# A change to a kernel

A Trainium2 kernel in Tile. Each change is traced through the code before it is run; then its result is given, and at the end why.

## The inputs

From the reference program:

~~~python
D_MODEL = 1024
BATCH = 1
SEQ = 2048
DEPTH = 1
GRID_W = 64
CTX_LEN = 256
D_MIX = D_MODEL
D_ATTN = D_MIX // 2
D_POOL = D_MIX - D_ATTN
MLA_HEADS = 4
QK_NOPE_DIM = 128
QK_ROPE_DIM = 64
QK_HEAD_DIM = QK_NOPE_DIM + QK_ROPE_DIM
V_HEAD_DIM = D_ATTN // MLA_HEADS
Q_LORA_RANK = 256
KV_LORA_RANK = 128
ROPE_AXIS_DIM = QK_ROPE_DIM // 2
ROPE_BASE = 10000.0
POOL_WINDOWS = (2, 4, 8, 16)
POOL_GROUPS = len(POOL_WINDOWS)
POOL_GROUP_DIM = D_POOL // POOL_GROUPS
Q_BLOCK = 128
NORM_EPS = 1e-6
OFF_CQ = 0
OFF_CKV = OFF_CQ + Q_LORA_RANK
OFF_KR = OFF_CKV + KV_LORA_RANK
OFF_GA = OFF_KR + QK_ROPE_DIM
OFF_PIN = OFF_GA + D_ATTN
OFF_GP = OFF_PIN + D_POOL
D_IN_PROJ = OFF_GP + D_POOL
kernel_name = "hymba_mla_pool_adaln_prefix"
_drawn_inputs = setup_inputs
def setup_inputs(seed: int = 0) -> dict:
    key = jax.random.key(seed)
    ks = jax.random.split(key, 20)
    f32 = jnp.float32
    nrm = lambda k, shape, s: jax.random.normal(k, shape, f32) * s
    return {
        "x": nrm(ks[0], (BATCH, SEQ, D_MODEL), 1.0),
        "c": nrm(ks[1], (BATCH, D_MODEL), 1.0),
        "ctx": nrm(ks[2], (BATCH, CTX_LEN, D_MODEL), 1.0),
        "c_ctx": nrm(ks[3], (D_MODEL,), 1.0),
        "w_mod": nrm(ks[4], (DEPTH, D_MODEL, 3 * D_MODEL), 0.5 * D_MODEL ** -0.5),
        "b_mod": nrm(ks[5], (DEPTH, 3 * D_MODEL), 0.02),
        "norm_g": 1.0 + nrm(ks[6], (DEPTH, D_MODEL), 0.1),
        "w_in": nrm(ks[7], (DEPTH, D_MODEL, D_IN_PROJ), D_MODEL ** -0.5),
        "q_lora_g": 1.0 + nrm(ks[8], (DEPTH, Q_LORA_RANK), 0.1),
        "w_uq": nrm(ks[9], (DEPTH, Q_LORA_RANK, MLA_HEADS * QK_HEAD_DIM), Q_LORA_RANK ** -0.5),
        "kv_lora_g": 1.0 + nrm(ks[10], (DEPTH, KV_LORA_RANK), 0.1),
        "w_ukv": nrm(ks[11], (DEPTH, KV_LORA_RANK, MLA_HEADS * (QK_NOPE_DIM + V_HEAD_DIM)), KV_LORA_RANK ** -0.5),
        "q_norm_g": 1.0 + nrm(ks[12], (DEPTH, QK_HEAD_DIM), 0.1),
        "k_norm_g": 1.0 + nrm(ks[13], (DEPTH, QK_HEAD_DIM), 0.1),
        "w_pool": nrm(ks[14], (DEPTH, POOL_GROUPS, POOL_GROUP_DIM, POOL_GROUP_DIM), POOL_GROUP_DIM ** -0.5),
        "pool_scale": 1.0 + nrm(ks[15], (DEPTH, D_POOL), 0.1),
        "w_out": nrm(ks[16], (DEPTH, D_MIX, D_MODEL), D_MIX ** -0.5),
    }
def setup_inputs(seed=0):
    import zlib
    import numpy as np
    out = dict(_drawn_inputs(seed))
    spreads = {}
    factors = {'ctx': 8.0,
     'c_ctx': 8.0,
     'b_mod': 5.518,
     'norm_g': 2.944,
     'q_lora_g': 8.0,
     'w_uq': 4.885,
     'kv_lora_g': 8.0,
     'q_norm_g': 8.0,
     'k_norm_g': 8.0,
     'pool_scale': 4.402}
    for name, (base, spread) in spreads.items():
        noise = np.random.default_rng([zlib.crc32(name.encode()), seed]).standard_normal(out[name].shape)
        drawn = base * np.exp(spread * noise) if base else spread * noise
        out[name] = __import__('jax').numpy.asarray(drawn.astype(out[name].dtype))
    for name, factor in factors.items():
        out[name] = (out[name] * factor).astype(out[name].dtype)
    return out
~~~

## The kernel

This version passes the check below. Parts that the changes do not touch are left out, as marked.

~~~python
from contextlib import ExitStack
import concourse.bass as bass
import concourse.tile as tile
from concourse import mybir
from concourse.masks import make_identity
from concourse._compat import with_exitstack
F32 = mybir.dt.float32
F32R = mybir.dt.float32r
F16 = mybir.dt.float16
AF = mybir.ActivationFunctionType
ALU = mybir.AluOpType
AX = mybir.AxisListType
S, L, D = 2048, 256, 1024
KT = D // 128
H = 4
DN, DR, DV = 128, 64, 128
DQK = DN + DR
QR = 256
NTOK = 448
HB = 256
NKEY = L + S
NJ = NKEY // 128
EPS = 1e-6
SCALE = DQK ** -0.5
KW = 1536
QKG, VG, PG = 2.0 ** 11, 2.0 ** 12, 15.0
LN2 = 0.6931471805599453
BUFS = {"W": 5, "B": 8, "M": 6, "T": 10, "U": 5}
STARTUP = "X0 N0 L0 K0 X1 A0 N1 B0 L1 C0 A1 D0 L2 E0 B1 K1 L3 G0 A2 E1 G1 C1 D1 B2 C2 A3 B3 E2 K2 F0 G2 R0 C3 K3 D2 E3 R1 R2 D3 G3 R3"
KPS = (8, 4, 0, 3)
LO_POOL = ((1, 0), (1, 1))
WLO_POOL = (0, 3)
TOK_ORDER = [(hf, k) for hf in (0, 1, "c", 2, 3, 4, 5, 6, 7) for k in range(2)]
TOK_STEPS = (0, 1, 5, 9, 14, 18, 27, 29, 30, 42, 48, 52, 55, 58, 63, 69, 72, 76)
AT = (0, 0, 2, 4, 6)
X_AT = {0: "c", 11: 2}
PROD_AT = {"c": (6, 2), 2: (16, 1), 4: (35, 3), 6: (54, 1)}
GATE_AT = (25, 3)
TW_AT = (3, 2)
KV_AT = 79
Q_AT = 87
ATT_AT = 88
ATT_N = 2
ATT_MAX = 18
LAG = 28
LAG_END, LAG_LAST = 28, 22
K_PF = (3, 5)
WO_AT = (1, 3, 5, 7, 11, 12, 13, 14)
BR_AT = 15
CHUNKS = ((0, 512), (512, 512), (1024, 512), (1536, 512), (2048, 256))
G_A, G_PIN, G_P = 448, 960, 1472
@with_exitstack
def tile_hybrid_block(ctx: ExitStack, tc: tile.TileContext, x, c, cx, c_ctx, w_mod, b_mod, norm_g,
                      w_in, q_lora_g, w_uq, kv_lora_g, w_ukv, q_norm_g, k_norm_g, w_pool,
                      pool_scale, w_out, rope_t, edge_t, out):
    nc = tc.nc
    x, cx, out = x[0], cx[0], out[0]
    w_mod, w_in, w_uq, w_ukv, w_pool, w_out = (w[0] for w in (w_mod, w_in, w_uq, w_ukv, w_pool, w_out))
    b_mod, norm_g, q_lora_g, kv_lora_g = b_mod[0], norm_g[0], q_lora_g[0], kv_lora_g[0]
    q_norm_g, k_norm_g, pool_scale, c = q_norm_g[0], k_norm_g[0], pool_scale[0], c[0]
    cst = ctx.enter_context(tc.tile_pool(name="cst", bufs=1))
    sb = ctx.enter_context(tc.tile_pool(name="sb", bufs=1))
    sm = ctx.enter_context(tc.tile_pool(name="sm", bufs=3))
    ps = ctx.enter_context(tc.tile_pool(name="ps", bufs=1, space=bass.MemoryType.PSUM))
    dr = ctx.enter_context(tc.tile_pool(name="dr", bufs=1, space=bass.MemoryType.DRAM))
    PBUFS = {"A": 5, "X": 2, "O": 1}
    uid = [0]
    def nm(s):
        uid[0] += 1
        return f"{s}{uid[0]}"
    def st(tag, shape, dt=F32):
        return sb.tile([128] + list(shape), dt, tag=tag, bufs=BUFS[tag], name=nm(tag))
    def pt(tag, shape=(512,), dt=F32):
        return ps.tile([128, *shape], dt, tag=tag, bufs=PBUFS[tag], name=nm("p" + tag))
    def small(n, tag):
        return sm.tile([128, n], F32, tag=tag, name=nm(tag))
    def split(src, hi, lo, eng=None):
        a = nc.scalar.activation(out=hi, in_=src, func=AF.Copy)
        (eng or nc.vector).tensor_tensor(out=lo, in0=src, in1=hi if hi.dtype == F16 else hi.bitcast(F32),
                                         op=ALU.subtract)
        return a.ins
    def rsqrt_mean(ssq, n, k, tag, gain=1.0):
        t = small(k, tag + "m")
        nc.vector.tensor_scalar(out=t, in0=ssq, scalar1=1.0 / (n * gain * gain), scalar2=EPS / (gain * gain),
                                op0=ALU.mult, op1=ALU.add)
        r = small(k, tag + "r")
        nc.gpsimd.tensor_tensor(out=r, in0=t, in1=nhalf[:, :k], op=ALU.pow)
        return r
    kd = dr.tile([H, 128, 3, NKEY], F16, name="kd")
    vd = dr.tile([128, NJ, 2, 128], F16, name="vd")
    qd = dr.tile([128, H * 4, 512, 2], F16, name="qd")
    qrd = dr.tile([128, 2 * 4, 512, 2], F16, name="qrd")
    gad = dr.tile([H, 128, S], F32, name="gad")
    brd = dr.tile([2, H, 128, S], F32, name="brd")
    gated = dr.tile([D], F32, name="gated")
    rvd = dr.tile([16, 512], F32, name="rvd")
    wd = dr.tile([12, 128, 2, KT, 128], F16, name="wd")
    ident = cst.tile([128, 128], F32, name="ident")
    make_identity(nc, ident)
    ident16 = cst.tile([128, 128], F16, name="ident16")
    nc.vector.tensor_copy(out=ident16, in_=ident)
    nhalf = cst.tile([128, 8], F32, name="nhalf")
    nc.vector.memset(nhalf, -0.5)
    junk = cst.tile([128, D], mybir.dt.bfloat16, name="junk")
    ones = cst.tile([128, 1], F32, name="ones")
    nc.vector.memset(ones, 1.0)
    ones2 = cst.tile([128, 128], F32, name="ones2")
    nc.vector.memset(ones2, 1.0)
    ssw = cst.tile([128, 20], F32, name="ssw")
    scl = cst.tile([128, 16], F32, name="scl")
    unscl = cst.tile([128, 14], F32, name="unscl")
    acs, shs = cst.tile([128, KT, 2], F32, name="acs"), cst.tile([128, KT, 2], F32, name="shs")
    queue = []
    def order(a, b, why):
        tc.add_manual_dep(b, a.name, mybir.DependencyInfo(mybir.DependencyClass.NoSync, mybir.DependencyReason.DATA),
                          reason=why)
    def load(out, in_):
        d = nc.sync.dma_start(out=out, in_=in_)
        if queue:
            if queue[-1] is not None:
                order(queue[-1], d.ins, "order of the first loads")
            queue.append(d.ins)
    queue.append(None)
    def to_cols(vecs, name):
        rows = st("T", [128])
        n = 0
        for v in vecs:
            k = v.shape[0] // 128
            load(out=rows[n:n + k, :], in_=v.rearrange("(a b) -> a b", b=128))
            n += k
        p = pt("X")
        nc.tensor.transpose(p[:, :n], rows[0:n, :], ident[0:n, 0:n])
        col = cst.tile([128, n], F32, name=name)
        nc.vector.tensor_copy(out=col, in_=p[:, :n])
        return col
    ccol = to_cols((c, c_ctx), "ccol")
    sc = cst.tile([128, 16], F32, name="sc")
    nc.scalar.activation(out=sc, in_=ccol, func=AF.Silu)
    half_src = {"c": (cx, 0)}
    for i in range(8):
        half_src[i] = (x, i * HB)
    xt = {}
    def load_x(hf):
        src, t0 = half_src[hf]
        t = st("B", [2, D])
        xt[hf] = t
        for k in range(2):
            load(out=t[:, k], in_=src[t0 + k * 128:t0 + (k + 1) * 128, :])
            ssq = small(1, "xs")
            nc.scalar.activation(out=junk, in_=t[:, k], func=AF.Square, accum_out=ssq)
            r = rsqrt_mean(ssq, D, 1, "x")
            nc.vector.tensor_scalar(out=t[:, k], in0=t[:, k], scalar1=r, scalar2=None, op0=ALU.mult)
    FORDER = [(f, g) for g in range(H) for f in (G_PIN, G_P, G_A)]
    wq = []
    def load_w(n):
        if n >= 24:
            w = st("B", [2, KT, 128], F16)
            nc.sync.dma_start(out=w, in_=wd[n % 12])
            wq.append(w)
            return
        f, g = FORDER[n % 12]
        raw = st("M", [KT, 128])
        load(out=raw, in_=w_in[:, f + g * 128:f + (g + 1) * 128].rearrange("(k p) n -> p k n", p=128))
        if n >= 12:
            w = st("B", [2, KT, 128], F16)
            split16(raw, w[:, 0], w[:, 1], scl[:, n - 12:n - 11])
            nc.sync.dma_start(out=wd[n - 12], in_=w)
        else:
            w = st("B", [2, KT, 128], F32R)
            split(raw, w[:, 0], w[:, 1])
            square(raw, n)
        wq.append(w)
    def scale_of(c, cols, bound=1.0):
        p = pt("X")
        nc.tensor.matmul(p[:, 0:cols.stop - cols.start], lhsT=ones2, rhs=ssw[:, cols], start=True, stop=True)
        t = small(1, "sca")
        nc.vector.reduce_sum(t, p[:, 0:cols.stop - cols.start], axis=AX.X)
        nc.vector.tensor_scalar(out=t, in0=t, scalar1=bound * 2.0 ** -30, scalar2=1e-30, op0=ALU.mult, op1=ALU.add)
        nc.gpsimd.tensor_tensor(out=scl[:, c:c + 1], in0=t, in1=nhalf[:, 0:1], op=ALU.pow)
    def unscale(c, a, b):
        nc.vector.tensor_tensor(out=unscl[:, c:c + 1], in0=scl[:, a:a + 1], in1=scl[:, b:b + 1], op=ALU.mult)
        nc.vector.reciprocal(out=unscl[:, c:c + 1], in_=unscl[:, c:c + 1])
    def split16(src, hi, lo, scale):
        nc.scalar.activation(out=hi, in_=src, func=AF.Copy, scale=scale)
        nc.vector.scalar_tensor_tensor(out=lo, in0=src, scalar=scale, in1=hi, op0=ALU.mult, op1=ALU.subtract)
    def square(src, c, scale=1.0):
        n = 1
        for k in src.shape[1:]:
            n *= k
        o = junk[:, 0:n]
        if len(src.shape) == 3:
            o = o.rearrange("p (a b) -> p a b", a=src.shape[1])
        nc.scalar.activation(out=o, in_=src, func=AF.Square, scale=scale, accum_out=ssw[:, c:c + 1])
    def feature_scales():
        p = pt("X")
        nc.tensor.matmul(p[:, 0:12], lhsT=ones2, rhs=ssw[:, 0:12], start=True, stop=True)
        t = cst.tile([128, 12], F32, name="fsc")
        nc.vector.tensor_scalar(out=t, in0=p[:, 0:12], scalar1=2.0 ** -30, scalar2=1e-30, op0=ALU.mult, op1=ALU.add)
        nc.gpsimd.tensor_tensor(out=scl[:, 0:12], in0=t, in1=nhalf[:, 0:1].broadcast_to([128, 12]), op=ALU.pow)
        nc.vector.tensor_scalar(out=unscl[:, 0:12], in0=scl[:, 0:12], scalar1=scl[:, 13:14], scalar2=None, op0=ALU.mult)
        nc.vector.reciprocal(out=unscl[:, 0:12], in_=unscl[:, 0:12])
    def mod_scale(si):
        for i, v in enumerate((ac, shc)):
            square(v[:, :, si], 16 + 2 * si + i, (32.0, 1.0)[i])
        scale_of(13 + si, slice(16 + 2 * si, 18 + 2 * si), 2.0)
        for o, v in ((acs, ac), (shs, shc)):
            nc.vector.tensor_scalar(out=o[:, :, si], in0=v[:, :, si], scalar1=scl[:, 13 + si:14 + si], scalar2=None,
                                    op0=ALU.mult)
    wt16 = []
# ... lines 210 to 229 left out
    def load_wtok(kk):
        raw = st("M", [2, NTOK])
        load(out=raw, in_=w_in[kk * 256:(kk + 1) * 256, 0:NTOK].rearrange("(k p) n -> p k n", p=128))
        k0 = kk % 2 * 2
        split(raw, wtok[0][kk // 2][:, k0:k0 + 2, :], wtok[1][kk // 2][:, k0:k0 + 2, :],
              nc.gpsimd if kk in WLO_POOL else None)
    scv = sc.rearrange("p (s k) -> p k s", k=KT)
    modc = cst.tile([128, 4, 4, 2], F32, name="modc")
    ac, shc = cst.tile([128, KT, 2], F32, name="ac"), cst.tile([128, KT, 2], F32, name="shc")
# ... lines 239 to 243 left out
    def produce(t, hf, k2):
# ... lines 245 to 248 left out
        for kk in range(2):
            for k in range(2):
                kt = k2 * 2 + kk
                nc.tensor.transpose(pv[:, kk, k * 128:(k + 1) * 128], t[:, k, kt * 128:(kt + 1) * 128], ident)
        h = st("T", [2, HB])
        for kk in range(2):
            kt = k2 * 2 + kk
            g_, s_ = (acs, shs) if hi.dtype == F16 else (ac, shc)
            nc.scalar.activation(out=h[:, kk, :], in_=pv[:, kk, :], func=AF.Identity,
                                 scale=g_[:, kt, si:si + 1], bias=s_[:, kt, si:si + 1])
        split(h, hi[:, k2 * 2:k2 * 2 + 2, :], lo[:, k2 * 2:k2 * 2 + 2, :], nc.gpsimd if (hf, k2) in LO_POOL else None)
    def tok_mm(p, hf, k, kts):
        hi, lo = hT[hf]
        c0 = QR if hf == "c" else 0
        for kt in kts:
            if hi.dtype == F16:
                wh, wl = (wt16[0][:, i, kt, c0:NTOK] for i in range(2))
            else:
                wh, wl = (w[kt // 4][:, kt % 4, c0:NTOK] for w in wtok)
            for n, (a, b) in enumerate(((hi, wh), (hi, wl), (lo, wh))):
                nc.tensor.matmul(p[:, c0:NTOK], lhsT=a[:, kt, k * 128:(k + 1) * 128], rhs=b,
                                 start=(kt == 0 and n == 0), stop=(kt == KT - 1 and n == 2))
    tokp = {}
    wms, accs = {}, {}
# ... lines 273 to 301 left out
    def mod_cols(b, s, mcv):
        sl = slice(2 * b, 2 * b + 2)
        nc.vector.tensor_tensor(out=modc[:, b, :, s], in0=mcv, in1=modc[:, b, :, s], op=ALU.add)
        nc.vector.scalar_tensor_tensor(out=ac[:, sl, s], in0=modc[:, b, 0:2, s], scalar=1.0, in1=normc[:, sl],
                                       op0=ALU.add, op1=ALU.mult)
        nc.vector.tensor_copy(out=shc[:, sl, s], in_=modc[:, b, 2:4, s])
    def mod_sum(b):
# ... lines 309 to 311 left out
        if k0:
            mp = pt("O")
            for k in range(k0):
                nc.tensor.matmul(mp[0:2, :], lhsT=scv[:, k, :], rhs=wm[k // 2][:, k % 2, :], start=(k == 0),
                                 stop=(k == k0 - 1))
            mrow = st("T", [512])
            nc.scalar.copy(out=mrow[0:2, :], in_=mp[0:2, :])
        for i in range(4):
            if k0:
                nc.tensor.matmul(mcv[:, i, :], lhsT=mrow[0:2, i * 128:(i + 1) * 128], rhs=ident[0:2, 0:2],
                                 start=True, stop=(k0 == KT))
            if k0 < KT:
                nc.tensor.matmul(mcv[:, i, 0:1], lhsT=accs[b][:, i * 128:(i + 1) * 128], rhs=ones,
                                 start=(k0 == 0), stop=True)
        for i, o in ((0, 8), (1, 0)):
# ... lines 327 to 335 left out
    def ctx_cols():
        for b in range(4):
            if KPS[b] < KT:
                mc = pt("X")
                for i in range(4):
                    nc.tensor.matmul(mc[:, i:i + 1], lhsT=accx[b // 2][:, b % 2, i * 128:(i + 1) * 128], rhs=ones,
                                     start=True, stop=True)
                mod_cols(b, 1, mc[:, 0:4])
            yield
    def vec_cols(n):
        nonlocal normc, bmc, qlc, kvlc, psc, qkc
        if n:
            col = to_cols((q_lora_g, kv_lora_g, q_norm_g[0:128], k_norm_g[0:128], pool_scale), "col2")
            qlc, kvlc, qkc, psc = col[:, 0:2], col[:, 2:3], col[:, 3:5], col[:, 5:9]
        else:
            col = to_cols((norm_g, b_mod[0:2 * D]), "col")
            normc, bmc = col[:, 0:8], col[:, 8:24]
    def first_tok(b, hf):
        for k in range(2):
            if b == 0:
                tokp[hf, k] = pt("A")
            tok_mm(tokp[hf, k], hf, k, (2 * b, 2 * b + 1))
# ... lines 358 to 382 left out
    act = {"L": mod_load, "X": load_x, "N": vec_cols, "K": load_wtok, "F": load_w, "R": load_rest,
           "A": lambda b: KPS[b] < KT and mod_sums(b), "B": mod_sum,
           "C": lambda b: produce(xt[0], 0, b), "E": lambda b: produce(xt[1], 1, b),
           "D": lambda b: first_tok(b, 0), "G": lambda b: first_tok(b, 1)}
# ... lines 387 to 390 left out
    edge = cst.tile([128, 4, 16], F32, name="edge")
    nc.sync.dma_start(out=edge, in_=edge_t.partition_broadcast(128))
    gr = cst.tile([128, 2, 2, DR], F32, name="gr")
# ... lines 394 to 406 left out
    gmx = cst.tile([128, 2, 4], F32, name="gmx")
    nc.vector.tensor_reduce(out=gmx, in_=gpm.rearrange("p s (a b) -> p s a b", a=4), op=ALU.max, axis=AX.X)
    gm = cst.tile([128, 8], F32, name="gm")
# ... lines 410 to 420 left out
    gqk = cst.tile([128, 1], F32, name="gqk")
# ... lines 422 to 424 left out
    def prod(hf):
        if hf not in xt:
            load_x(hf)
        t = xt.pop(hf)
        hw = st("B", [2, KT, HB], F16)
        hT[hf] = (hw[:, 0], hw[:, 1])
        for k2 in range(KT // 2):
            produce(t, hf, k2)
            yield
    def tok(hf, k):
        is_c = hf == "c"
        c0 = QR if is_c else 0
        j = k if is_c else 2 + hf * 2 + k
        n16 = j - 2
# ... lines 439 to 444 left out
        if hT[hf][0].dtype == F16:
            nc.scalar.activation(out=u[:, c0:NTOK], in_=p[:, c0:NTOK], func=AF.Copy,
                                 scale=unscl[:, 12 + is_c:13 + is_c])
        else:
            nc.scalar.copy(out=u[:, c0:NTOK], in_=p[:, c0:NTOK])
        yield
        if not is_c:
            cs = st("U", [2, DR])
            nc.sync.dma_start(out=cs, in_=rope_t[hf * 2 + k])
# ... lines 454 to 457 left out
        for i, (a, b) in enumerate(((0, 256), (256, 384), (384, 448))):
            if i or not is_c:
                nc.scalar.activation(out=junk[:, a:b], in_=u[:, a:b], func=AF.Square, accum_out=ssq[:, i:i + 1])
        rkv = rsqrt_mean(ssq[:, 1:2], 128, 1, "kv")
        nc.vector.tensor_scalar(out=u[:, 256:384], in0=u[:, 256:384], scalar1=rkv, scalar2=None, op0=ALU.mult)
        kr = sm.tile([128, DR], F32, tag="krp", bufs=2, name=nm("kr"))
        if is_c:
            nc.gpsimd.tensor_tensor(out=kr, in0=u[:, 384:448], in1=kg, op=ALU.mult)
        else:
            rq = rsqrt_mean(ssq[:, 0:1], QR, 1, "cq")
            nc.vector.tensor_scalar(out=u[:, 0:256], in0=u[:, 0:256], scalar1=rq, scalar2=None, op0=ALU.mult)
            kr2 = sm.tile([128, DR], F32, tag="krq", bufs=2, name=nm("kr2"))
# ... lines 470 to 476 left out
        yield
        first = 2 if is_c else 0
        tp = pt("X")
        for i in range(first, 3):
            nc.tensor.transpose(tp[:, i * 128:(i + 1) * 128], u[:, i * 128:(i + 1) * 128], ident)
        lh, ll = st("T", [3, 128], F32R), st("T", [3, 128], F32R)
        tv = tp[:, 0:384].rearrange("p (i n) -> p i n", i=3)
        split(tv[:, first:], lh[:, first:], ll[:, first:])
        yield
        vp = st("T", [2, 128], F16)
# ... lines 487 to 491 left out
        for n, (a, w) in enumerate(((lh, 0), (lh, 1), (ll, 0))):
            nc.tensor.matmul(kp, lhsT=a[:, 2, :], rhs=uk[w], start=(n == 0), stop=(n == 2))
        k4 = kp.rearrange("p (h n) -> p h n", h=H)
        sk = small(H, "sk")
# ... lines 496 to 506 left out
        ksl = slice(j * 128, (j + 1) * 128)
        if not is_c:
            qs = st("M", [H, DQK])
            qsf = qs.rearrange("p h n -> p (h n)")
            sqq = small(H, "sq")
            for b in range(2):
                qp = pt("A")
                n = 0
                for i in range(2):
                    for a, w in ((lh, 0), (lh, 1), (ll, 0)):
                        nc.tensor.matmul(qp[:, 0:384], lhsT=a[:, i, :], rhs=uq[w][:, i, b * 384:(b + 1) * 384],
                                         start=(n == 0), stop=(n == 5))
                        n += 1
# ... lines 520 to 537 left out
        for h in range(H):
            nc.tensor.transpose(tp[:, h * 128:(h + 1) * 128], kn[:, h, :], ident)
        kh, kl = st("T", [H, 128], F16), st("T", [H, 128], F16)
        khf, klf = kh.rearrange("p h n -> p (h n)"), kl.rearrange("p h n -> p (h n)")
# ... lines 542 to 546 left out
        for h in range(H):
            nc.tensor.transpose(tk[:, h], krp[:, h].rearrange("p c d -> p (c d)"), ident16)
        rk3 = st("U", [H, 128], F16)
        nc.vector.tensor_copy(out=rk3, in_=tk)
# ... lines 551 to 554 left out
        for h in range(H):
            nc.tensor.transpose(tp[:, h * 128:(h + 1) * 128], qs[:, h, 0:DN], ident)
        qo = st("T", [512, 2], F16)
        split(tp, qo[:, :, 0], qo[:, :, 1])
# ... lines 559 to 561 left out
        for i in range(2):
            nc.tensor.transpose(tp[:, i * 128:(i + 1) * 128],
                                m1[:, 2 * i:2 * i + 2, :].rearrange("p h n -> p (h n)"), ident)
        qro = st("U", [256, 2], F16)
# ... lines 566 to 568 left out
    pinc = cst.tile([128, H, 16], F32, name="pinc")
    nc.vector.memset(pinc, 0.0)
    gpc = cst.tile([128, H, 8], F32, name="gpc")
    nc.vector.memset(gpc, 0.0)
    def feat_mm(n, halves, got):
# ... lines 574 to 579 left out
        for i, hf in enumerate(halves):
            hi, lo = hT[hf]
            m = 0
            for kt in range(KT):
                for a, b in ((0, hi), (0, lo), (1, hi)):
                    nc.tensor.matmul(p[:, i * HB:(i + 1) * HB], lhsT=w[:, a, kt, :], rhs=b[:, kt, :],
                                     start=(m == 0), stop=(m == 23))
                    m += 1
# ... lines 588 to 590 left out
    def feat(b):
# ... lines 592 to 597 left out
        for g in range(H):
# ... lines 599 to 632 left out
            nc.scalar.activation(out=gp[:, 8:520], in_=got.pop(), func=AF.Silu, scale=un[1])
            if not last:
                nc.gpsimd.tensor_copy(out=gpc[:, g, :], in_=gp[:, 512:520])
            yield
# ... lines 637 to 641 left out
            while n0 < e:
                n1 = e if e - n0 <= 512 else n0 + 260
                pp = pt("O")
                for n, (w, r) in enumerate(((wph, ph), (wph, pl), (wpl, ph))):
                    nc.tensor.matmul(pp[:, 0:n1 - n0], lhsT=w[:, g, :], rhs=r[:, n0:n1],
                                     start=(n == 0), stop=(n == 2))
                bo = st("T", [512])
# ... lines 649 to 653 left out
    def gate_row():
# ... lines 655 to 668 left out
        for n in range(2):
            p = pt("X")
            nc.tensor.matmul(p[0:1, :], lhsT=ones, rhs=acc[:, n * 512:(n + 1) * 512], start=True, stop=True)
            nc.vector.tensor_tensor(out=g[0:1, n * 512:(n + 1) * 512], in0=p[0:1, :],
                                    in1=bm[0:1, n * 512:(n + 1) * 512], op=ALU.add)
        nc.sync.dma_start(out=gated.unsqueeze(0), in_=g[0:1, :])
    def iter_call(f, *a):
        f(*a)
        yield
    def run(*gens):
        for g in gens:
            for _ in g:
                pass
# ... lines 682 to 703 left out
    K, V, qop = {}, [], {}
    def load_k(h, tiles=(0, 1)):
        for i in tiles:
            n = min(KW, NKEY - i * KW)
            t = st("B", [3, n], F16)
            nc.sync.dma_start(out=t, in_=kd[h, :, :, i * KW:i * KW + n])
            K.setdefault(h, []).append(t)
    wuv = []
    def load_v():
        t = st("B", [NJ, 2, 128], F16)
        nc.sync.dma_start(out=t, in_=vd)
        V.append(t)
        raw, w = st("T", [512]), st("M", [2, 512], F32R)
        nc.sync.dma_start(out=raw.rearrange("p (h n) -> p h n", h=H),
                          in_=w_ukv.rearrange("p (h t n) -> p t h n", h=H, t=2)[:, 1])
        nc.vector.tensor_scalar(out=raw, in0=raw, scalar1=kvlc, scalar2=1.0 / VG, op0=ALU.mult, op1=ALU.mult)
        split(raw, w[:, 0], w[:, 1])
        wuv.append(w)
    def load_q(blk):
        h, qb = blk
        t = st("M", [2, 512, 2], F16)
        r0 = (h % 2) * 64
        nc.sync.dma_start(out=t[:, 0], in_=qd[:, h * 4 + qb])
        for r in (0, 64):
            nc.sync.dma_start(out=t[r:r + 64, 1], in_=qrd[r0:r0 + 64, h // 2 * 4 + qb])
        qop[blk] = t.rearrange("p a (s i x) c -> p a c s i x", s=2, i=2)
    tbuf, pbuf = [], []
    blocks = [(h, qb) for h in range(H) for qb in range(4)]
    NP = 2 * len(blocks)
    TP, RS = {}, {}
    def flat(t):
        return t.rearrange("p a b c d -> p (a b c d)")
    def ksegs(c0, w):
        segs = []
        while w:
            i, o = divmod(c0, KW)
            n = min(w, KW - o)
            segs.append((i, o, n))
            c0, w = c0 + n, w - n
        return segs
    def scores(p, i):
        blk = blocks[p // 2]
        kt, q = K[blk[0]], qop[blk]
        if i == 0:
            if p < 2:
# ... lines 749 to 751 left out
        sp = []
        for n, (c0, w) in enumerate(CHUNKS):
            b = pt("A" if n < 4 else "X")
            s0 = 0
            for ki, o, sn in ksegs(c0, w):
                for m, (a, c, kc) in enumerate(((0, 0, 0), (0, 0, 1), (0, 1, 0), (1, 0, 2), (1, 1, 2))):
                    nc.tensor.matmul(b[:, s0:s0 + sn], lhsT=q[:, a, c, p % 2, i], rhs=kt[ki][:, kc, o:o + sn],
                                     start=(m == 0), stop=(m == 4))
                s0 += sn
# ... lines 761 to 768 left out
        if p == NP - 1:
            for n, (c0, w) in enumerate(CHUNKS):
                nc.scalar.activation(out=flat(TP[p])[:, i * NKEY + c0:i * NKEY + c0 + w], in_=sp[n][:, :w], func=AF.Exp,
                                     bias=ng, scale=escale, accum_out=rs[:, n:n + 1])
            RS.setdefault(p // 2, []).append(rs)
            yield
            return
        for n, (c0, w) in enumerate(CHUNKS):
            e = st("T", [512])
            nc.scalar.activation(out=e[:, :w], in_=sp[n][:, :w], func=AF.Exp, bias=ng, scale=escale,
                                 accum_out=rs[:, n:n + 1])
            j0, j1 = c0 // 128, (c0 + w) // 128
            nc.vector.transpose(TP[p][:, :, i, j0:j1, :].rearrange("p q j b -> p j q b"),
                                e[:, :w].rearrange("p (j q b) -> p j q b", q=4, b=32))
        RS.setdefault(p // 2, []).append(rs)
        yield
    PT, pool_last, pv_done = {}, [], []
    def shuffle(p):
        src = TP.pop(p)
        if p < 3:
            pbuf.append(st("W", [4, 2, NJ, 32]))
        dst = pbuf[p % 3]
        for iq in range(4):
            for jq in range(4):
                last = nc.sync.dma_start(out=dst[32 * jq:32 * jq + 32, iq], in_=src[32 * iq:32 * iq + 32, jq])
        PT[p] = dst
        return last.ins
    O = {}
    def pv_mm(p, o, j2, t):
        for jj in range(2):
            j = 2 * j2 + jj
            for m, (a, c) in enumerate(((0, 0), (1, 0), (0, 1))):
                i = nc.tensor.matmul(o, lhsT=V[0][:, j, a], rhs=t[:, c, jj], start=(j == 0 and m == 0),
                                     stop=(j == NJ - 1 and m == 2))
        pv_done.append(i.ins)
    def out_bank(p):
        if p // 2 not in O:
            O[p // 2] = pt("OX"[p // 2 % 2])
        return O[p // 2][:, (p % 2) * 256:(p % 2) * 256 + 256]
    def pv_last(p):
        o = out_bank(p)
        e = flat(TP.pop(p))
        for j2 in range(NJ // 2):
            b = pt("A")
            bv = b.rearrange("p (j q i b) -> p j q i b", j=2, q=4, i=2)
            for jj in range(2):
                for i in range(2):
                    j0 = i * NKEY + (2 * j2 + jj) * 128
                    nc.tensor.transpose(bv[:, jj, :, i, :], e[:, j0:j0 + 128], ident)
            t = st("M", [2, 2, 8, 32], F16)
            tail.append(split(b.rearrange("p (j x b) -> p j x b", j=2, x=8), t[:, 0], t[:, 1]))
            pv_mm(p, o, j2, t)
            yield
    def pv(p):
# ... lines 823 to 825 left out
        def halves(j2):
            t = st("M", [2, 2, 8, 32], F16)
            s2 = src[:, :, 2 * j2:2 * j2 + 2, :].rearrange("p x j b -> p j x b")
            a = nc.scalar.activation(out=t[:, 0], in_=s2, func=AF.Copy)
            if p == NP - 2:
                tail.append(a.ins)
            eng = nc.vector if j2 == 4 or (p == NP - 2 and j2 % 2) else nc.gpsimd
            lo = eng.tensor_tensor(out=t[:, 1], in0=s2, in1=t[:, 0], op=ALU.subtract)
            if eng is nc.gpsimd:
                pool_last.append(lo.ins)
            ts.append(t)
        for j2 in range(NJ // 2):
            if j2 == 0:
                halves(0)
                halves(1)
            if j2 + 2 < NJ // 2:
                halves(j2 + 2)
            t = ts.pop(0)
            pv_mm(p, o, j2, t)
            yield
    def norm(n):
        h, qb = blocks[n]
        s4 = small(4, "s4")
        for i in range(4):
            nc.vector.reduce_sum(s4[:, i:i + 1], RS[n][i], axis=AX.X)
        nc.vector.reciprocal(out=s4, in_=s4)
        b = pt("XO"[n % 2])
        nc.tensor.transpose(b[0:4, 0:128], s4, ident)
        rr = sm.tile([4, 128], F32, tag="rr", bufs=2, name=nm("rr"))
        nc.vector.tensor_copy(out=rr, in_=b[0:4, 0:128])
        nc.sync.dma_start(out=rvd[n].rearrange("(s n i r) -> s i n r", s=2, n=4, i=2)[0],
                          in_=rr[0:2].rearrange("i (n r) -> i n r", n=4))
        nc.sync.dma_start(out=rvd[n].rearrange("(s n i r) -> s i n r", s=2, n=4, i=2)[1],
                          in_=rr[2:4].rearrange("i (n r) -> i n r", n=4))
        rb = st("T", [512])
        nc.sync.dma_start(out=rb, in_=rvd[n].partition_broadcast(128))
        ga = st("T", [512])
        nc.sync.dma_start(out=ga, in_=gad[h, :, qb * 512:(qb + 1) * 512])
        return ga, rb
    def gate_norm(ga, rb):
        m = nc.gpsimd.tensor_tensor(out=ga.rearrange("p (r n) -> p r n", n=16),
                                    in0=ga.rearrange("p (r n) -> p r n", n=16),
                                    in1=rb.rearrange("p (n r) -> p r n", n=16), op=ALU.mult)
        order(pool_last[-1], m.ins, "the halves come first")
        return ga
    def latents(n):
        o = O.pop(n)
        ol = [st("T", [512], F32R) for _ in range(2)]
        split(o, *ol)
        return ol, o
    def finish(n, ol, gau):
        h, qb = blocks[n]
        ol, b = ol
        for m, (a, c) in enumerate(((0, 0), (1, 0), (0, 1))):
            i = nc.tensor.matmul(b, lhsT=wuv[0][:, a, h * 128:(h + 1) * 128], rhs=ol[c], start=(m == 0), stop=(m == 2))
            order(pv_done[-1], i.ins, "products of the next block come first")
        br = st("T", [512])
        nc.vector.tensor_tensor(out=br.rearrange("p (r n) -> p r n", n=16),
                                in0=b.rearrange("p (n r) -> p r n", n=16),
                                in1=gau.rearrange("p (r n) -> p r n", n=16), op=ALU.mult)
        nc.sync.dma_start(out=brd[0, h, :, qb * 512:(qb + 1) * 512], in_=br)
    wo, wraw, tail, sums_made = {}, {}, [], []
    def load_wo(a, b):
        raw = st("B", [4, 512])
        nc.sync.dma_start(out=raw, in_=w_out[a * 512:(a + 1) * 512, b * 512:(b + 1) * 512]
                          .rearrange("(k p) n -> p k n", p=128))
        wraw[a, b] = raw
    def wo_pair(key, raw, tag, engs=(None, None)):
        if tag == "W":
            w = st("W", [2, 4, 512], F32R)
            wo[key] = (w[:, 0], w[:, 1])
        else:
            wo[key] = (st("B", [4, 512], F32R), st("B", [4, 512], F32R))
        hi, lo = wo[key]
        for k, eng in zip((0, 2), engs):
            a = nc.scalar.activation(out=hi[:, k:k + 2], in_=raw[:, k:k + 2], func=AF.Copy)
            order(tail[-1], a.ins, "the last block of attention comes first")
            (eng or nc.vector).tensor_tensor(out=lo[:, k:k + 2], in0=raw[:, k:k + 2], in1=hi[:, k:k + 2].bitcast(F32),
                                    op=ALU.subtract)
            yield
    def out_weights():
        for a, b in ((0, 0), (0, 1), (1, 0), (1, 1)):
            yield from wo_pair(f"B{a}{b}", wraw[a, b], "W", (nc.gpsimd, nc.gpsimd) if a == 0 else (None, None))
    def wo_sums():
        def wo_sum(out, a, b, op):
            for k in (0, 2):
                i = nc.vector.tensor_tensor(out=out[:, k:k + 2], in0=a[:, k:k + 2], in1=b[:, k:k + 2], op=op)
                order(op_last[3], i.ins, "the first operands come first")
                sums_made.append(i.ins)
        b00, b01, b10, b11 = (wraw.pop((a, b)) for a in range(2) for b in range(2))
        t1, t2 = st("B", [4, 512]), st("B", [4, 512])
        wo_sum(t1, b01, b00, ALU.subtract)
        wo_sum(b01, b11, b01, ALU.subtract)
        yield
        wo_sum(t2, b01, b00, ALU.add)
        yield from wo_pair("T2", t2, "W")
        wo_sum(t2, b10, t2, ALU.subtract)
        yield from wo_pair("T1", t1, "B")
        yield from wo_pair("T3", b01, "B")
        yield from wo_pair("T4", t2, "W")
    def pv_all():
        ol = None
        for p in range(NP - 2):
            if p % 2:
                gr_ = norm(p // 2)
            for k, _ in enumerate(pv(p)):
                if k == 3 and ol:
                    finish(p // 2 - 1, ol, gate_norm(*gaus))
                    ol = None
                yield
            if p % 2:
                ol, gaus = latents(p // 2), gr_
        for k, _ in enumerate(pv_last(NP - 1)):
            if k == 3:
                finish(NP // 2 - 2, ol, gate_norm(*gaus))
                gr_ = norm(NP // 2 - 1)
            yield
        yield from pv(NP - 2)
        finish(NP // 2 - 1, latents(NP // 2 - 1), gate_norm(*gr_))
    PER = 10
    WO_PF = {26: (0, 0), 27: (0, 1), 28: (1, 0), 29: (1, 1)}
    pg = pv_all()
    def attn():
        done = 0
        for p in range(NP):
            if p % 2 == 0 and p // 2 + 1 < len(blocks):
                load_q(blocks[p // 2 + 1])
            gc = p * PER
            h = p // 8 + 1
            for i in range(2):
                for _ in scores(p, i):
                    gc += 1
                    lag = LAG - max(0, min(LAG - LAG_LAST, (gc - LAG_END * PER) / 4))
                    while done < (gc - lag) * 9 / PER:
                        next(pg)
                        done += 1
                    yield
            if p == NP - 1:
                return
            with tc.issue_after(shuffle(p)):
                if h < H and p % 8 in K_PF:
                    load_k(h, (K_PF.index(p % 8),))
                if p in WO_PF:
                    load_wo(*WO_PF[p])
                if p == 30:
                    pairs.append(load_pair(0))
    FORM = ((1, "A00", "B00"), (6, "S2", "T2"), (5, "S1", "T1"), (7, "S3", "T3"), (2, "A01", "B10"),
            (3, "S4", "B11"), (4, "A11", "T4"))
    pairs, op_last = [], []
    def load_pair(t2):
        br, xr = st("B", [8, HB]), st("B", [2, 2, 512])
        nc.sync.dma_start(out=br, in_=brd[:, :, :, t2 * HB:(t2 + 1) * HB].rearrange("a h p n -> p (a h) n"))
        nc.sync.dma_start(out=xr.rearrange("p k n c -> p k (n c)"),
                          in_=x[t2 * HB:(t2 + 1) * HB, :].rearrange("(k p) n -> p k n", p=128))
        return br, xr
    def close(t2, xr, k, n, o, c0=0, c1=512, ops=(ALU.mult, ALU.add)):
        last = t2 == 7 and (k, n) == (1, 0)
        eng = nc.vector if last else nc.gpsimd
        for a, op in zip((g[n], xr[:, k, n]), (ALU.mult, ALU.add)):
            if op in ops:
                eng.tensor_tensor(out=o[:, c0:c1] if op == ALU.mult else xr[:, k, n, c0:c1], in0=o[:, c0:c1],
                                  in1=a[:, c0:c1], op=op)
        r0 = t2 * HB + k * 128
        nc.sync.dma_start(out=out[r0:r0 + 128, n * 512 + c0:n * 512 + c1], in_=xr[:, k, n, c0:c1])
    def products(b, c, w, first, last_, c0=0, c1=512, kts=range(4)):
        for kt in kts:
            for m, (x0, x1) in enumerate(((0, 0), (0, 1), (1, 0))):
                nc.tensor.matmul(b[:, c0:c1], lhsT=c[:, x0, kt, :], rhs=w[x1][:, kt, c0:c1],
                                 start=(first and kt == kts[0] and m == 0), stop=(last_ and kt == kts[-1] and m == 2))
    def operand(src):
        c = st("M", [2, 4, 128], F32R)
        a = nc.scalar.activation(out=c[:, 0], in_=src, func=AF.Copy)
        if sums_made:
            order(sums_made[5], a.ins, "the first sums of the weights come first")
        op_last.append(nc.vector.tensor_tensor(out=c[:, 1], in0=src, in1=c[:, 0].bitcast(F32), op=ALU.subtract).ins)
        return c
    def blocks_of(br):
        return {f"A{m}{k}": br[:, 4 * k:4 * k + 4, m * 128:(m + 1) * 128] for m in range(2) for k in range(2)}
    def plain_pair(t2, br, xr):
        v = blocks_of(br)
        c = {key: operand(v[key]) for key in ("A00", "A10", "A01", "A11")}
        bank = {}
        yield
        for a in range(2):
            for n in range(2):
                for m in range(2):
                    if a == 0:
                        bank[m, n] = pt("A")
                    products(bank[m, n], c[f"A{m}{a}"], wo[f"B{a}{n}"], a == 0, a == 1)
                    yield
                    if a:
                        o = st("T", [512])
                        nc.vector.tensor_tensor(out=o, in0=bank[m, n], in1=g[n], op=ALU.mult)
                        close(t2, xr, m, n, o, ops=(ALU.add,))
    def sums_of(br):
        v = blocks_of(br)
        for key, a, b, op in (("S1", "A10", "A11", ALU.add), ("S2", "S1", "A00", ALU.subtract),
                              ("S3", "A00", "A10", ALU.subtract), ("S4", "A01", "S2", ALU.subtract)):
            v[key] = v["A10"] if key == "S3" else st("T", [4, 128])
            nc.vector.tensor_tensor(out=v[key], in0=v[a], in1=v[b], op=op)
        return v
    def out_pair(t2, v, xr, early={}):
        def add(b, a, c0=0, c1=512):
            o = st("T", [512])
            nc.vector.tensor_tensor(out=o[:, c0:c1], in0=b[:, c0:c1], in1=a[:, c0:c1], op=ALU.add)
            return o
        for i, a, b in (FORM if t2 > 1 else [FORM[j] for j in (0, 4, 5, 1, 2, 3, 6)]):
            c = early.pop(a, None) or operand(v[a])
            pb = pt("A")
            cols = ((0, 256), (256, 512)) if t2 == 7 and i == 4 else ((0, 512),)
            for c0, c1 in cols:
                products(pb, c, wo[b], True, True, c0, c1)
            if i == 1:
                p1 = st("T", [512])
                nc.scalar.copy(out=p1, in_=pb)
            elif i == 6:
                u = add(pb, p1)
            elif i == 5:
                z = add(pb, u)
                if t2 == 1:
                    close(t2, xr, 0, 1, add(p3, z))
            elif i == 7:
                close(t2, xr, 1, 1, add(pb, z))
                y = add(pb, u)
            elif i == 2:
                close(t2, xr, 0, 0, add(pb, p1))
            elif i == 3:
                p3 = pb
                if t2 > 1:
                    close(t2, xr, 0, 1, add(pb, z))
            else:
                for c0, c1 in cols:
                    close(t2, xr, 1, 0, add(pb, y, c0, c1), c0, c1)
            yield
    queue.clear()
    load_w(1)
    at = attn()
    step = 0
    for b in range(4):
        if b:
            run(prod(2 * b + 1))
            if b < 3:
                load_x(2 * b + 2)
        for _ in feat(b):
            for g in plan.pop(step, ()):
                next(g, None)
            if step in X_AT:
                load_x(X_AT[step])
            if step == KV_AT:
                load_k(0, (0,))
            if step == Q_AT:
                load_k(0, (1,))
                load_q(blocks[0])
                load_v()
            if step >= ATT_AT:
                for _ in range(min(ATT_N, ATT_MAX - (step - ATT_AT) * ATT_N)):
                    next(at)
            step += 1
    for _ in at:
        pass
    ow = out_weights()
    gb = st("M", [D])
    nc.sync.dma_start(out=gb, in_=gated.partition_broadcast(128))
    g = [gb[:, 0:512], gb[:, 512:1024]]
    for n, _ in enumerate(pg):
        for _ in range(WO_AT.count(n)):
            next(ow)
        if n == BR_AT:
            first = plain_pair(0, *pairs.pop())
            next(first)
    for _ in ow:
        pass
    sums = wo_sums()
    early = {}
    for n, _ in enumerate(first):
        if n == 0:
            br, xr = load_pair(1)
        if n < 3:
            next(sums, None)
        elif n == 3:
            early["A00"], early["A01"] = (operand(blocks_of(br)[key]) for key in ("A00", "A01"))
            v = sums_of(br)
        elif n == 5:
            early["S4"] = operand(v["S4"])
        else:
            next(sums, None)
    for _ in sums:
        pass
    for t2 in range(1, 8):
        nxt = None
        for n, _ in enumerate(out_pair(t2, v, xr, early)):
            if n == 1 and t2 < 7:
                br, nxr = load_pair(t2 + 1)
            if n == 3 and t2 < 7:
                nv = sums_of(br)
        if t2 < 7:
            v, xr = nv, nxr
_INS = ['x', 'c', 'ctx', 'c_ctx', 'w_mod', 'b_mod', 'norm_g', 'w_in', 'q_lora_g', 'w_uq', 'kv_lora_g',
        'w_ukv', 'q_norm_g', 'k_norm_g', 'w_pool', 'pool_scale', 'w_out']
_TABS = ('rope_t', 'edge_t')
def _shape_tables():
    import numpy as np
    row = np.repeat(np.arange(S // 64, dtype=np.float32), 64)
    colp = np.tile(np.arange(64, dtype=np.float32), S // 64)
    inv = np.float32(10000.0) ** (-np.arange(16, dtype=np.float32) / np.float32(16))
    ar, ak = row[:, None] * inv, colp[:, None] * inv
    ang = np.concatenate([ar, ar, ak, ak], axis=-1).astype(np.float32)
    cos, sin = np.cos(ang).astype(np.float32), np.sin(ang).astype(np.float32)
    sin[:, 0:16] *= -1
    sin[:, 32:48] *= -1
    rope = np.stack([cos, sin], axis=1).reshape(16, 128, 2, DR)
    edge = np.ones((4, 16), np.float32)
    t = np.concatenate([np.arange(8), np.arange(S - 8, S)])
    for g in range(4):
        w = 2 ** (g + 1)
        cnt = np.clip(t - w // 2 + w, 0, S) - np.clip(t - w // 2, 0, S)
        edge[g] = (np.float32(w) / cnt.astype(np.float32)).astype(np.float32)
    return [np.ascontiguousarray(a) for a in (rope, edge.reshape(64))]
def kernel(**inputs):
    import numpy as _np
    import concourse.bacc as _bacc
    import concourse.tile as _tile
    from concourse import mybir as _mybir
    from concourse.bass_utils import run_bass_kernel_spmd as _run
    nc = _bacc.Bacc("TRN2", target_bir_lowering=False, num_devices=1, dynamic_dma_scratch_size=1024)
    arrays, args = {}, []
    vals = [(n, _np.ascontiguousarray(inputs[n])) for n in _INS]
    vals += list(zip(_TABS, _shape_tables()))
    for name, a in vals:
        arrays[f"in_{name}_dram"] = a
        args.append(nc.dram_tensor(f"in_{name}_dram", a.shape, _mybir.dt.from_np(a.dtype), kind="ExternalInput").ap())
    args.append(nc.dram_tensor("out_0_dram", (1, S, D), F32, kind="ExternalOutput").ap())
    with _tile.TileContext(nc, schedule_with_timeline_sim=True) as tc:
        tile_hybrid_block(tc, *args)
    r = _run(nc, [arrays], core_ids=[0])
    return r.results[0]["out_0_dram"]
~~~

## The check

Each version is built for the chip and then run in the instruction-level simulator with its race detector on. The run must end, and the outputs must be finite and agree with the reference within bounds. A version can fail by a data race, a semaphore race, a deadlock, NaN or inf, wrong values, a read of memory that it has not written, or a refusal by the build. The simulator fills memory that was never written with NaN and refuses most reads of bytes that still belong to an earlier tile. Tile gives a tile its slot at its first write; tiles of one tag take their slots in the order in which the code first writes them, while other ready work may be reordered; a deadlock over slots is found when the kernel is built.

## Change 1, to the kernel above

~~~diff
--- before.py
+++ after.py
@@ -990,8 +990,11 @@
     def products(b, c, w, first, last_, c0=0, c1=512, kts=range(4)):
         for kt in kts:
             for m, (x0, x1) in enumerate(((0, 0), (0, 1), (1, 0))):
-                nc.tensor.matmul(b[:, c0:c1], lhsT=c[:, x0, kt, :], rhs=w[x1][:, kt, c0:c1],
-                                 start=(first and kt == kts[0] and m == 0), stop=(last_ and kt == kts[-1] and m == 2))
+                i = nc.tensor.matmul(b[:, c0:c1], lhsT=c[:, x0, kt, :], rhs=w[x1][:, kt, c0:c1],
+                                     start=(first and kt == kts[0] and m == 0),
+                                     stop=(last_ and kt == kts[-1] and m == 2))
+                if not sums_made:
+                    order(pv_done[-1], i.ins, "products with V come first, as they hold a buffer")
     def operand(src):
         c = st("M", [2, 4, 128], F32R)
         a = nc.scalar.activation(out=c[:, 0], in_=src, func=AF.Copy)
~~~

### Trace

1. The single hunk, in `products`, does two things. Each matmul's instruction is now kept as `i`, with operands, start and stop flags unchanged. While `sums_made` is empty, `order(pv_done[-1], i.ins, ...)` adds a scheduling edge. Tags concerned: operands `c` ("M", 6 slots), banks "A" (5), weights "W" and "B". No shape, semaphore or byte count changes.

2. Which way does the edge point? `order(a, b, why)` calls `tc.add_manual_dep(b, a.name, ...)`, the form used by `finish` for "products of the next block come first", so `a` goes first. The product matmul must therefore follow the instruction in `pv_done[-1]` at trace time.

3. Which matmuls get it? `plain_pair(0, ...)` is started at `n == BR_AT` by `next(first)`, which stops at the bare `yield` after the four `operand` calls, so no product is traced there. Products begin in `for n, _ in enumerate(first)`, after `pg` is exhausted. The first trip traces `bank[0, 0]`: 4 kt by 3 terms, 12 matmuls with `sums_made` empty. At `n == 0`, `next(sums, None)` runs two `wo_sum` calls and appends four entries. From `bank[1, 0]` on no edge is added, and `out_pair` never gets one. `pv_done` is nonempty, so the index is legal.

4. Which instruction is `pv_done[-1]` then? `pv_all` runs p = 0..29, then `pv_last(31)`, then `pv(30)`. The last append is the final matmul of `pv_mm(30, o, 8, t)`, with j = 17, m = 2. That matmul reads the `t` that `halves(8)` wrote.

5. When is that `t` traced, relative to the operands? NJ = 18, so each block yields 9 times: 30*9 + 9 + 9 = 288 yields. PER = 10 gives gc = 320 at the end of `attn`; the yields inside `scores` are partly left out, but PER and the five chunks agree. The lag is 28 - 6 = 22, and `done < 298*9/10 = 268.2` stops at 269. There remain 19 yields, n = 0..18: n = 0 is p = 29's j2 = 8, n = 1..9 are `pv_last`, n = 10..18 are `pv(30)`. Thus n = 15 is j2 = 5, where `halves(7)` has already been traced. The four operands are traced there. On n = 16, j2 = 6 calls `halves(8)`, whose `st("M", ...)` comes after the operands. A smaller gc would only leave more `t` tiles after them.

6. Count the "M" slots at that point. `wuv[0]` (`w` in `load_v`) is read by the last `finish`, after all of `pv(30)`: one slot. `gb` is written before the `pg` loop and read through `g[n]` until the end: one slot. The operands A00, A10, A01, A11 take four. The sum is 6 = BUFS["M"], with `halves(8)` as the seventh. Tiles of a tag are first written in code order, so all four operands are placed before it.

7. Can one of these slots come free before the last PV matmul? `wuv[0]` cannot: the last `finish` reads it with `ol` made by `latents(15)`, which reads the completed accumulation. `gb` cannot either: the closes follow the products. A00 is read by the `bank[0, 0]` products, which now wait on the last PV matmul.

8. Could A10, whose products have no edge, be freed instead? Its first product writes `bank[1, 0]`, an "A" tile. "A" tiles are first written in code order, so `bank[1, 0]` comes after `bank[0, 0]`, whose first write carries the edge. A01 and A11 accumulate into those banks with `a == 1`, later still. None escapes.

9. Was this passage open before? Without the edge, A00 needs only B00 and B01, traced in `out_weights` at n = 1..7, plus "A" banks that `pv_last` has released. Its products may run ahead of the last PV products, release A00's slot and let `halves(8)` in. The new edge closes exactly that route.

10. The cycle is: `halves(8)`'s tile needs an operand's slot; that operand's release needs products behind `bank[0, 0]`; these need `pv_mm` j2 = 8; that needs `halves(8)`. Reordering by the scheduler cannot break it, since each link is a dependency or a first-write order. Values and PSUM flags are untouched, so no other fault precedes it. The forecast is a slot deadlock found when the kernel is built.

Verdict before the run: it deadlocks (chance of passing: 4 in 100).

### Result

The version deadlocked.

~~~text
DeadlockException: Deadlock detected!
Tile M2483_13874 (needed by I-13875, InstActivation from kernel.py::829) is waiting for a slot of tag 'M' of pool 'sb' (bufs=6); all of that tag's slots are held by M1158_6442, M2439_13620, M2479_13862, M2480_13865, M2481_13868, M2482_13871.
Tile B2490_13923 (needed by I-13925, InstTensorTensor from kernel.py::912) is waiting for a slot of tag 'B' of pool 'sb' (bufs=8); all of that tag's slots are held by B1156_6439, B2238_12475, B2280_12707, B2324_12959, B2367_13202, B2408_13430, B2488_13919, B2489_13920.
If the tiles on a line above must be live at the same time, raise bufs= for their tag or give some of them another tag.
  line 1161, in kernel: with _tile.TileContext(nc, schedule_with_timeline_sim=True) as tc:
~~~

## Trying a fix

Steps 5 to 10 found it: M2483 is the tile of `halves(8)`. Its six holders are M1158 (`wuv[0]`), M2439 (`gb`) and M2479 to M2482, the four operands. The waiting B2490 is `t1`, stuck behind V. A repair must trace the operands after that tile, keeping the new edge.

~~~diff
--- before.py
+++ after.py
@@ -47,5 +47,5 @@
 K_PF = (3, 5)
 WO_AT = (1, 3, 5, 7, 11, 12, 13, 14)
-BR_AT = 15
+BR_AT = 16
 CHUNKS = ((0, 512), (512, 512), (1024, 512), (1536, 512), (2048, 256))
 G_A, G_PIN, G_P = 448, 960, 1472
~~~

At n = 16 the generator has traced `halves(8)` before the operands, so every PV tile is first written ahead of them. The operands then take slots that finished PV products release; none of these waits for a plain product. Two M slots stay with `wuv[0]` and `gb`, four circulate. The edge then points at work that can finish, after which V frees a B slot for `t1`. The remaining risk is the left-out code and the later release of the first `br`. Chance of passing: 93 in 100.

The patched version passed the check.

The pass confirms that with `BR_AT = 16` the slots no longer close a circle, and the new edge in `products` stays whole; the patched version was not run on a chip. The patch cures the fault for the check and adds no edge of its own. It gives up the earlier place of the four operands in the order of the "M" tiles. The section above says that a repair must trace the operands after that tile; this is too wide, since the message also names more `bufs` or another tag as ways out, and neither was tried. `BR_AT` remains tied to the trip on which `halves(8)` is called.

## Why change 1 failed

The rule that decides the case is in the statement of the check: tiles of one tag are first written in the order in which the code writes them, so `halves(8)` cannot take a slot ahead of the four operands. Before the change the `bank[0, 0]` products had no edge, so they and the `bank[0, 1]` products, the other readers of A00, could run early and free its slot.

On a chip. The build stops while the instructions are being ordered, so no program exists and nothing reaches a chip.

The trace in hindsight. The cause was reached before the run. Steps 5 and 6 decided it, with 19 remaining yields, the operands on trip 15, `halves(8)` on trip 16, and 1 + 1 + 4 = 6 slots. Step 8 closed the escape through A10.

Step 5 took 320 yields of `scores` although they are partly left out; the pass of the patched version, which moves the operands by one trip only, agrees with that count. Step 9's early run of the A00 products in the passing kernel is inference, supported by that kernel's pass. The trace did not foresee the "B" line, which does not change the cause.

To carry over. When an ordering edge is added between two instruction streams that share a tag's slots, list the tiles that the later stream claims before the earlier stream's last first write, and check that a slot is left for each tile that the earlier stream has still to write, or can be released without crossing the new edge.
